# A change to a kernel

A Trainium2 kernel in raw Bass. Each change is traced through the code before it is run; then its result is given, and at the end why.

## The inputs

From the reference program:

~~~python
D_MODEL = 1024
BATCH = 1
SEQ = 256
DEPTH = 2
EPS = 1e-6
CHUNK = 128
RET_HEADS = 4
RET_DK = 256
RET_DV = 512
RET_QK = RET_HEADS * RET_DK
RET_V = RET_HEADS * RET_DV
ROPE_BASE = 10000.0
SSD_INNER = 2 * D_MODEL
SSD_HEADDIM = 64
SSD_HEADS = SSD_INNER // SSD_HEADDIM
SSD_GROUPS = 4
SSD_HPG = SSD_HEADS // SSD_GROUPS
SSD_STATE = 128
SSD_CONV = 4
SSD_BC = SSD_GROUPS * SSD_STATE
SSD_CONV_CH = SSD_INNER + 2 * SSD_BC
D_FF = -(-8 * D_MODEL // (3 * 256)) * 256
IN_SIZES = (RET_QK, RET_QK, RET_V, RET_V, SSD_INNER, SSD_CONV_CH, SSD_HEADS, D_MODEL, D_MODEL)
D_IN = sum(IN_SIZES)
GRID_W = 64
CTX_LEN = 256
N_HEADS = 8
Q_LORA = 256
KV_LORA = 128
QK_NOPE = 64
QK_ROPE = 32
V_HEAD = 64
ATT_WIDTH = N_HEADS * V_HEAD
ATT_SCALE = (QK_NOPE + QK_ROPE) ** -0.5
Q_BLOCK = 128
FOURIER_WIDTH = 256
POOL_WINDOWS = (2, 4, 8, 16)
POOL_GROUP = 64
POOL_WIDTH = POOL_GROUP * len(POOL_WINDOWS)
N_BRANCH = 3
PEER_HEADS = 8
N_KEYS = 128
N_EXPERTS = N_KEYS * N_KEYS
def setup_inputs(seed=0):
    out = dict(first_inputs(seed))
    for name, value in second_inputs(seed + 1).items():
        if name != "x":
            out[name + "_2"] = value
    return out
def setup_inputs(seed=0):
    import zlib
    import numpy as np
    out = dict(_drawn_inputs(seed))
    spreads = {}
    factors = {'d_skip': 4.579,
     'ssd_norm_w': 3.056,
     'ctx_2': 3.904,
     'b_mod_2': 3.782,
     'norm1_g_2': 6.611,
     'norm2_g_2': 35.968,
     'b_gate_2': 8.0,
     'q_norm_g_2': 8.0,
     'kv_norm_g_2': 8.0,
     'pool_scale_2': 8.0,
     'final_g_2': 8.335}
    for name, (base, spread) in spreads.items():
        noise = np.random.default_rng([zlib.crc32(name.encode()), seed]).standard_normal(out[name].shape)
        drawn = base * np.exp(spread * noise) if base else spread * noise
        out[name] = __import__('jax').numpy.asarray(drawn.astype(out[name].dtype))
    for name, factor in factors.items():
        out[name] = (out[name] * factor).astype(out[name].dtype)
    return out
~~~

## The kernel

This version passes the check below. Parts that the changes do not touch are left out, as marked.

~~~python
from contextlib import ExitStack
import concourse.bass as bass
from concourse import mybir
import numpy as np
P = 128
EPS = 1e-6
F32 = mybir.dt.float32
U32 = mybir.dt.uint32
ALU = mybir.AluOpType
ACT = mybir.ActivationFunctionType
AX = mybir.AxisListType
COLS = [("nmix", 8), ("nffn", 8), ("snw", 16), ("cw", 96), ("cb", 24),
        ("qg", 2), ("kvg", 1), ("psc", 2), ("bg", 24)]
NCOL = sum(n for _, n in COLS)
ROWS = [("dtb", 32), ("alog", 32), ("dsk", 32)]
ATT_SCALE = 96 ** -0.5
GELU_C = 0.7978845608028654
class Queue:
    def __init__(self, eng, sem):
        self.eng, self.sem, self.count, self.seen = eng, sem, 0, {}
    def wait(self, *tokens):
        for sem, value in tokens:
            if self.seen.get(sem.name, 0) < value:
                self.eng.wait_ge(sem, value)
                self.seen[sem.name] = value
    def __call__(self, issue, *tokens):
        self.wait(*tokens)
        issue(self.eng).then_inc(self.sem, 1)
        self.count += 1
        return (self.sem, self.count)
    def quiet(self, issue, *tokens):
        self.wait(*tokens)
        issue(self.eng)
    @property
    def last(self):
        return (self.sem, self.count)
class Lane:
    def __init__(self, sem):
        self.sem, self.count = sem, 0
    def start(self, q, issue, *tokens):
        q.wait(*tokens)
        issue(q.eng).then_inc(self.sem, 16)
        self.count += 16
        return (self.sem, self.count)
class Slot:
    def __init__(self, ap, lane=None):
        self.ap, self.lane, self.free, self.full = ap, lane, (), ()
class Ring:
    def __init__(self, slots):
        self.slots, self.at = slots, 0
    def take(self):
        s = self.slots[self.at % len(self.slots)]
        self.at += 1
        return s
class Arena:
    def __init__(self, base, start, size):
        self.base, self.start, self.size, self.at = base, start, size, 0
    def get(self, n, shape=None, parts=P):
        assert self.at + n <= self.size, (self.at, n, self.size)
        o = self.start + self.at
        self.at += n
        ap = self.base[0:parts, o:o + n]
        if shape is not None and len(shape) == 2:
            ap = ap.rearrange("p (a b) -> p a b", a=shape[0])
        elif shape is not None and len(shape) == 3:
            ap = ap.rearrange("p (a b c) -> p a b c", a=shape[0], b=shape[1])
        return ap
class Env:
    def __init__(self, wring, psums, q):
        self.wring, self.psums, self.q = wring, psums, q
def build(nc, t, out):
    ctx = ExitStack()
    with ctx:
        BIG_N = 53184
        big = ctx.enter_context(nc.sbuf_tensor("big", [P, BIG_N], F32))
        banks = [ctx.enter_context(nc.psum_tensor(f"bank{i}", [P, 512], F32))[:, :] for i in range(8)]
        def sem(name):
            return ctx.enter_context(nc.semaphore(name))
        PE = Queue(nc.tensor, sem("s_pe"))
        V = Queue(nc.vector, sem("s_v"))
        S = Queue(nc.scalar, sem("s_s"))
        G = Queue(nc.gpsimd, sem("s_g"))
        SP = Queue(nc.sync, sem("s_sp"))
        lane_c = Lane(sem("d_c"))
        lane_st = Lane(sem("d_st"))
        mods = nc.dram_tensor("mods", [2, 2, 6, 1024], F32, kind="Internal").ap()
        whole = Arena(big, 0, BIG_N)
# ... lines 88 to 93 left out
        X = whole.get(2048, (2, 1024))
        C = whole.get(2048, (2, 1024))
        KC = whole.get(2048, (8, 256), parts=96)
        VC = whole.get(1024, (2, 512))
        small = whole.get(64)
        smallb = whole.get(64)
        A0 = whole.at
        A_SIZE = 27648
        B0 = A0 + A_SIZE
        B_SIZE = BIG_N - B0
        col = {}
# ... lines 105 to 122 left out
        for dst, src in consts:
            cst = lane_c.start(SP, lambda e: e.dma_start(dst, src))
        ones_ok = V(lambda e: e.memset(ones, 1.0))
        prep = []
# ... lines 127 to 131 left out
        for q in (PE, V, S, G):
            q.wait(*ready)
        def join(*queues):
            tokens = [PE.last, V.last, S.last, G.last]
            for q in queues or (PE, V, S, G):
                q.wait(*tokens)
            return tokens
        def weights(env, src, n, *more):
            s = env.wring.take()
            ap = s.ap[:, 0:n]
            s.full = s.lane.start(env.q, lambda e: e.dma_start(ap, src), *s.free, *more)
            return s
        def mm(o, lhsT, rhs, start, stop, *tokens):
            PE.quiet(lambda e: e.matmul(o, lhsT, rhs, start=start, stop=stop), *tokens)
        def mm_end(o, lhsT, rhs, start, stop, *tokens):
            return PE(lambda e: e.matmul(o, lhsT, rhs, start=start, stop=stop), *tokens)
        def group(o, pairs, *tokens):
            n = len(pairs)
            for i, (a, b) in enumerate(pairs):
                f = mm_end if i == n - 1 else mm
                r = f(o, a, b, i == 0, i == n - 1, *tokens)
            return r
        def by_token(env, w, wt, hT, hT_ok, n=256, off=0):
            ps = env.psums.take()
            o = ps.ap[:, 0:2 * n].rearrange("p (t n) -> p t n", t=2)
            for tt in range(2):
                done = group(o[:, tt, :], [(hT[:, k, tt * P:tt * P + P], wt[:, k, off:off + n])
                                           for k in range(hT.shape[1])], w.full, *hT_ok, *ps.free)
            return ps, o, done
        def by_channel(env, w, wt, hT, hT_ok, m=2, off=0):
            ps = env.psums.take()
            o = ps.ap[:, 0:m * 256].rearrange("p (m t) -> p m t", m=m)
            for i in range(m):
                done = group(o[:, i, :], [(wt[:, k, off + i * P:off + i * P + P], hT[:, k, :])
                                          for k in range(hT.shape[1])], w.full, *hT_ok, *ps.free)
            return ps, o, done
        def bc(ap, n):
            return ap.unsqueeze(2).to_broadcast([ap.shape[0], ap.shape[1], n])
        def bcm(ap, m):
            return ap.unsqueeze(1).to_broadcast([ap.shape[0], m, ap.shape[1]])
        def rstd(sm, ss_ok, n, mul, add):
            a = V(lambda e: e.tensor_scalar(sm[:, 4:4 + n], sm[:, 0:n], mul, add, ALU.mult, ALU.add), *ss_ok)
            return G(lambda e: e.tensor_tensor(sm[:, 8:8 + n], sm[:, 4:4 + n],
                                               sm[:, 12:13].to_broadcast([P, n]), ALU.pow), a)
        V(lambda e: e.memset(small, -0.5))
        half = V(lambda e: e.memset(smallb, -0.5))
        G.wait(half)
        def sumsq(sm, src, dump, i, *tokens):
            return S(lambda e: e.activation(dump, src, ACT.Square, accum_out=sm[:, i:i + 1]), *tokens)
        def transposed(env, blocks, dst, src_ok, dst_free, scale=None, eng=None):
# ... lines 182 to 184 left out
            for i, b in enumerate(blocks):
                issue = (lambda e: e.transpose(o[:, i, :], b, ident))
                if i == n - 1:
                    done = PE(issue, *src_ok, *ps.free)
                else:
                    PE.quiet(issue, *src_ok, *ps.free)
            if scale is not None:
                r = V(lambda e: e.tensor_tensor(dst, o, bc(scale, P), ALU.mult), done, *dst_free)
            elif eng is V:
                r = V(lambda e: e.tensor_copy(dst, o), done, *dst_free)
            else:
                r = S(lambda e: e.copy(dst, o), done, *dst_free)
            ps.free = (r,)
            return r
        def first_block(env, env2, envy):
            ar = Arena(big, A0, A_SIZE)
            hT = ar.get(2048, (8, 256))
            wslots = [Slot(ar.get(2048), Lane(sem(f"wa{i}"))) for i in range(3)]
# ... lines 203 to 207 left out
            MT = ar.get(2048, (8, 256))
# ... lines 209 to 218 left out
            lc = Lane(sem("d_ca"))
            lc.start(SP, lambda e: e.dma_start(rmask.rearrange("p a b -> p (a b)"), t["rmask"]))
            ca = lc.start(SP, lambda e: e.dma_start(rope.rearrange("p a b -> p (a b)"), t["rope"]))
            for q in (V, S):
                q.wait(ca)
            sm = small
            def norm_to_hT(scale_cols, x_ok, free):
                for tt in range(2):
                    ss = sumsq(sm, X[:, tt, :], hn[:, tt, :], tt, *x_ok, *free)
                r = rstd(sm, (ss,), 2, 1.0 / 1024, EPS)
                for tt in range(2):
                    h = V(lambda e: e.tensor_scalar(hn[:, tt, :], X[:, tt, :], sm[:, 8 + tt:9 + tt], None,
                                                    ALU.mult), r, ss)
                    for g in range(2):
                        ok = transposed(env2, [hn[:, tt, (4 * g + i) * P:(4 * g + i + 1) * P] for i in range(4)],
                                        hT[:, 4 * g:4 * g + 4, tt * P:(tt + 1) * P], (h,), free,
                                        scale=scale_cols[:, 4 * g:4 * g + 4])
                return ok
            for l in range(2):
                free = join()
                hT_ok = (norm_to_hT(col[l, "nmix"], (), free),)
                yield
                nblk = [0]
                def chunk():
                    w = weights(env, t["w1"][l, nblk[0]], 2048)
                    nblk[0] += 1
                    return w, w.ap.rearrange("p (k n) -> p k n", k=8)
# ... lines 246 to 248 left out
                D = [dts[:, i, :] for i in range(10)]
# ... lines 250 to 270 left out
                for c in range(2):
                    done = mm_end(ps.ap[:, 32 * c:32 * c + 32], umask, la[:, c, :], True, True, la_ok, *ps.free)
                done = mm_end(ps.ap[:, 64:96], ones, la[:, 0, :], True, True)
                acs = d32[7]
                a = V(lambda e: e.tensor_copy(D[7], ps.ap[:, 0:64]), done)
# ... lines 276 to 299 left out
                def swish2(o, done, ps, dst, dst_free):
                    h = th.take()
                    b = S(lambda e: e.activation(h.ap, o, ACT.Tanh, scale=0.5), done, *h.free)
                    r = V(lambda e: e.scalar_tensor_tensor(dst, h.ap, 1.0, o, ALU.add, ALU.mult), b, *dst_free)
                    ps.free = h.free = (r,)
                    return r
# ... lines 306 to 312 left out
                YT = area[:, 0:16, :]
                y_ok = []
                def group_inputs(g, got):
# ... lines 316 to 326 left out
                    for i in range(2):
# ... lines 328 to 330 left out
                        got["z_ok"] = swish2(o, done, ps, zs.ap[:, :, 256 * i:256 * i + 256], zs.free)
                        c, ct, a, _, n = got["turn"].pop(0)
                        for tt in range(2):
                            got["xs_ok"] = transposed(
# ... lines 335 to 340 left out
                def group_heads(g, got):
# ... lines 342 to 344 left out
                    BT, CT = qk[:, g, :], qk[:, 4 + g, :]
                    mm(ps.ap[:, 0:256], BT[:, 0:128], CT, True, True, *BC_ok, *ps.free)
                    done = mm_end(ps.ap[:, 256:384], BT[:, 128:256], CT[:, 128:256], True, True)
                    cb2 = cb.ap.rearrange("p a b -> p (a b)")
                    V(lambda e: e.tensor_tensor(cb2[:, 0:128], ps.ap[:, 0:128], umask, ALU.mult), done, *cb.free)
# ... lines 350 to 354 left out
                    for j in range(0, 10, 2):
                        for h, d, a in before:
                            x0, x1 = xs.ap[:, 0, 64 * h:64 * h + 64], xs.ap[:, 1, 64 * h:64 * h + 64]
                            mm(yp[0].ap[:, 64 * h:64 * h + 64], d.ap[:, 0, :], x0, True, True,
                               a, xs_ok, *yp[0].free, *yp[1].free)
                            mm(yp[1].ap[:, 64 * h:64 * h + 64], d.ap[:, 1, :], x0, True, False)
                            done = mm_end(yp[1].ap[:, 64 * h:64 * h + 64], d.ap[:, 2, :], x1, False, True)
                            d.free = (done,)
                        if j == 8:
# ... lines 364 to 366 left out
                        for jj in range(2):
                            for c in range(2):
                                h = 8 * g + j + jj
                                done = mm_end(pa.ap[:, 256 * jj + 128 * c:256 * jj + 128 * c + 128],
                                              la[:, c, h:h + 1].to_broadcast([P, P]), umask,
                                              True, True, la_ok, *pa.free)
                        pa_ok = done
                        dd = [dec.take() for _ in range(2)]
# ... lines 375 to 440 left out
                def head_qk(h, got):
                    half = qk[:, 4 * (h % 2):4 * (h % 2) + 4, :]
                    hfree = ssd_done if h < 2 else sc_done[h - 2]
                    qk_ok = []
                    for i in range(2):
# ... lines 446 to 460 left out
                def head_inputs(h, got):
                    yield from head_qk(h, got)
                    yield from head_vg(got)
                def head_products(h, got):
                    half, vs, gs = got["half"], got["vs"], got["gs"]
                    ps = env2.psums.take()
                    Q, K = half[:, 0:2, :], half[:, 2:4, :]
# ... lines 468 to 478 left out
                    yp = [envy.psums.take() for _ in range(2)]
                    d0 = mm_end(yp[0].ap[:, :], s.ap[:, 0, :], vs.ap[:, 0, :], True, True, s_ok, got["v_ok"],
                                *yp[0].free)
                    mm(yp[1].ap[:, :], s.ap[:, 1, :], vs.ap[:, 0, :], True, False, *yp[1].free)
                    d1 = mm_end(yp[1].ap[:, :], s.ap[:, 2, :], vs.ap[:, 1, :], False, True)
                    s.free = (d1,)
                    for tt, dd in ((0, d0), (1, d1)):
# ... lines 486 to 503 left out
                gots = [{"turn": []} for _ in range(8)]
                yield from group_inputs(0, gots[0])
                for g in range(4):
                    nxt = group_inputs(g + 1, gots[g + 1]) if g < 3 else head_vg(gots[4])
                    yield from beside(nxt, 4, group_heads(g, gots[g]), 6)
                def merge(first, y_ok):
                    for i in range(4):
# ... lines 511 to 516 left out
                        for m in range(2):
                            n = 2 * i + m
                            w = weights(env, t["wro"][l, 0 if first else 1, n], 2048)
                            wk = w.ap.rearrange("p (k n) -> p k n", k=16)
                            ps = env.psums.take()
# ... lines 522 to 524 left out
                            if first:
                                r = V(lambda e: e.scalar_tensor_tensor(MT[:, n, :], s.ap[:, m, :], 1.0,
                                                                       ps.ap[:, 0:256], ALU.add, ALU.mult),
                                      done, s_ok)
                            else:
                                c = tmp.take()
                                r = V(lambda e: e.scalar_tensor_tensor(c.ap[:, 0:256], s.ap[:, m, :], 1.0,
# ... lines 532 to 540 left out
                last_merge = []
                yield from merge(True, y_ok)
                ssd_done = (PE.last, V.last, S.last)
                yield from head_qk(0, gots[4])
                for h in range(4):
                    nxt = head_inputs(h + 1, gots[5 + h]) if h < 3 else iter(())
                    yield from beside(nxt, 6, head_products(h, gots[4 + h]), 3)
                yield from merge(False, ry_ok)
                for i in range(4):
                    w = weights(env, t["wo"][l, i], 2048)
# ... lines 551 to 555 left out
                yield
                free = join()
                hT_ok = (norm_to_hT(col[l, "nffn"], (x_ok,), free),)
                yield
# ... lines 560 to 595 left out
                yield
            free = join()
            fl = Lane(sem("d_fn"))
            fw = MT.rearrange("p a b -> p (a b)")[:, 0:1024]
            f_ok = fl.start(SP, lambda e: e.dma_start(fw, t["fnorm"][0].to_broadcast([P, 1024])), *free)
            full_norm(sm, X, hn, fw, f_ok)
        def beside(a, na, b, nb):
            live = [[a, na, 0], [b, nb, 0]]
            while live:
                w = min(live, key=lambda w: (w[2] + 0.5) / w[1])
                step = next(w[0], "over")
                if step == "over":
                    live.remove(w)
                else:
                    w[2] += 1
                    yield step
        def full_norm(sm, X, dump, fw, f_ok):
            for tt in range(2):
                ss = sumsq(sm, X[:, tt, :], dump[:, tt, :], tt, V.last)
            r = rstd(sm, (ss,), 2, 1.0 / 1024, EPS)
            for tt in range(2):
                a = V(lambda e: e.scalar_tensor_tensor(X[:, tt, :], X[:, tt, :], sm[:, 8 + tt:9 + tt], fw,
                                                       ALU.mult, ALU.mult), r, f_ok)
            return a
        def modulation(env, ar):
# ... lines 621 to 650 left out
            mod_ok.extend(stored[-2:])
            for q in (SP, G):
                q.wait(*stored[-2:])
        mod_ok = []
        def modulate(env, sm, ar, X, l, vec, which, gname, h, hT):
# ... lines 656 to 675 left out
        def low_rank(env, sm, w, hT, hT_ok, n, off, wt, tmp, dst, gcols):
            ps, o, done = by_token(env, w, wt, hT, hT_ok, n=n, off=off)
            for tt in range(2):
                ss = sumsq(sm, o[:, tt, :], tmp[:, tt, :], tt, done)
            r = rstd(sm, (ss,), 2, 1.0 / n, EPS)
            for tt in range(2):
                a = V(lambda e: e.tensor_scalar(tmp[:, tt, :], o[:, tt, :], sm[:, 8 + tt:9 + tt], None, ALU.mult),
                      r, ss)
                ps.free = (a,)
                ok = transposed(env, [tmp[:, tt, i * P:i * P + P] for i in range(n // P)],
                                dst[:, :, tt * P:tt * P + P], (a,), (), scale=gcols)
            return ok
        def rotated(env, ap, n, ap_ok, cs, tmp):
            ps = env.psums.take()
            o = ps.ap[0:96, 0:256 * n].rearrange("p (n t) -> p n t", n=n)
            done = mm_end(o, pmat, ap, True, True, ap_ok, *ps.free)
            a = V(lambda e: e.tensor_tensor(tmp, o, bcm(cs[:, 1, :], n), ALU.mult), done, V.last)
            ps.free = (a,)
            b = V(lambda e: e.tensor_tensor(ap, ap, bcm(cs[:, 0, :], n), ALU.mult), done)
            return V(lambda e: e.tensor_tensor(ap, ap, tmp, ALU.add), a, b)
        def keys_values(env, sm, ar, l, hT, K, Vv, cs):
            ckn = ar.get(256, (2, 128))
            ckvT = ar.get(256, (1, 256))
            rt = ar.get(512, (2, 256), parts=96) if cs is not None else None
            w = weights(env, t["wkv"][l], 8 * 160)
            wt = w.ap[:, 0:1280].rearrange("p (k n) -> p k n", k=8)
            ok = low_rank(env, sm, w, hT, env.hT_ok, P, 0, wt, ckn, ckvT, col[l, "kvg"])
            ps = env.psums.take()
            done = group(ps.ap[64:96, 0:256], [(wt[:, k, 128:160], hT[:, k, :]) for k in range(8)], *ps.free)
            w.free = (done,)
            if cs is None:
                r = S(lambda e: e.copy(K[64:96, :, :], bcm(ps.ap[64:96, 0:256], 8)), done)
                ps.free = (r,)
            else:
                z = V(lambda e: e.memset(rt[:, 0, :], 0.0))
                a = V(lambda e: e.tensor_copy(rt[64:96, 0, :], ps.ap[64:96, 0:256]), done, z)
                ps.free = (a,)
                a = rotated(env, rt[:, 0:1, :], 1, a, cs, rt[:, 1:2, :])
                r = S(lambda e: e.copy(K[64:96, :, :], bcm(rt[64:96, 0, :], 8)), a)
            yield
            w = weights(env, t["wukv"][l], 1024)
            for h in range(0, 8, 2):
                ps = env.psums.take()
                o = ps.ap[0:64, :].rearrange("p (n t) -> p n t", n=2)
                for i in range(2):
                    done = mm_end(o[:, i, :], w.ap[:, 64 * (h + i):64 * (h + i) + 64], ckvT[:, 0, :], True, True,
                                  w.full, ok, *ps.free)
                r2 = S(lambda e: e.copy(K[0:64, h:h + 2, :], o), done)
                ps.free = (r2,)
            for tt in range(2):
                ps = env.psums.take()
                done = mm_end(ps.ap[:, :], ckvT[:, 0, tt * P:tt * P + P], w.ap[:, 512:1024], True, True, *ps.free)
                r3 = V(lambda e: e.tensor_copy(Vv[:, tt, :], ps.ap[:, :]), done)
                ps.free = (r3,)
            w.free = (done,)
            yield
            env.kv_ok = (r, r2, r3)
        def mixer(env, sm, ar, l, hT, X, vec, rope_on, tk):
            cs = None
            if rope_on:
                cs = ar.get(512, (2, 256), parts=96)
                ck = env.rl.start(env.q, lambda e: e.dma_start(cs.rearrange("p a b -> p (a b)"), t["cs"]), *tk)
                for q in (V,):
                    q.wait(ck)
                K = ar.get(2048, (8, 256), parts=96)
                Vv = ar.get(1024, (2, 512))
            else:
                K, Vv = KC, VC
            attT = ar.get(1024, (4, 256))
            mark = ar.at
            yield from keys_values(env, sm, ar, l, hT, K, Vv, cs)
            cqn = ar.get(512, (2, 256))
            cqT = ar.get(512, (2, 256))
            Q = ar.get(2048, (8, 256), parts=96)
# ... lines 750 to 770 left out
            w.free = (PE.last,)
            nk = 4 if rope_on else 2
            ao = None
            for tt in range(2):
                for h in range(8):
                    ps = env.psums.take()
                    qh = Q[:, h, tt * P:tt * P + P]
                    pairs = [KC, K] if rope_on else [K]
                    for i, kk in enumerate(pairs):
                        done = mm_end(ps.ap[:, 256 * i:256 * i + 256], qh, kk[:, h, :], True, True,
                                      q_ok, *env.kv_ok, *ps.free)
                    sc = ps.ap[:, 0:nk * P]
# ... lines 783 to 795 left out
                    ps = env.psums.take()
                    vals = [VC[:, 0, :], VC[:, 1, :]] + ([Vv[:, 0, :], Vv[:, 1, :]] if rope_on else [])
                    done = group(ps.ap[:, 0:64], [(pt.ap[:, i, :], vals[i][:, 64 * h:64 * h + 64])
                                                  for i in range(nk)], pt_ok, *ps.free)
# ... lines 800 to 804 left out
                aT = transposed(env, [att[:, tt, i * P:i * P + P] for i in range(4)],
                                attT[:, :, tt * P:tt * P + P], (at_ok,), ())
            tk = join()
            ar.at = mark
            zfT = ar.get(512, (2, 256))
            AB = ar.get(1024, (2, 512))
# ... lines 811 to 816 left out
            MT = ar.get(2048, (8, 256))
# ... lines 818 to 825 left out
            FC = w.ap[:, 0:1024].rearrange("p (k n) -> p k n", k=2)
            FL = w.ap[:, 1024:2048].rearrange("p (k s n) -> p k s n", k=2, s=2)
# ... lines 828 to 848 left out
            PM = w.ap.rearrange("p (k g n) -> p k g n", k=2, g=4)
# ... lines 850 to 860 left out
            for m in range(2):
                done = mm_end(ps.ap[:, 256 * m:256 * m + 256], w.ap[:, 128 * m:128 * m + 128], poT[:, m, :],
                              True, True, w.full, p_ok, *ps.free)
            w.free = (done,)
            o = ps.ap[:, :].rearrange("p (m t) -> p m t", m=2)
# ... lines 866 to 868 left out
            for c in range(4):
# ... lines 870 to 883 left out
                for b, (src, k0, n, ok) in enumerate(((attT, 0, 4, aT), (fT, 4, 2, f_ok), (pyT, 6, 2, py_ok))):
# ... lines 885 to 889 left out
                    dst = MT[:, 2 * c:2 * c + 2, :]
                    r = V(lambda e: e.scalar_tensor_tensor(dst if b == 0 else ty, sg[b], 1.0, o, ALU.add, ALU.mult),
                          done, s_ok[b], V.last)
                    ps.free = (r,)
# ... lines 894 to 903 left out
                                                       ALU.mult, ALU.mult), done, k2, V.last)
                ps.free = (a,)
                xc = X[:, :, 256 * i:256 * i + 256]
                a = V(lambda e: e.tensor_tensor(xc, xc, ty, ALU.add), a)
                yield
        def peer(env, sm, start, size, gslots, lanes, l, X, vec, side=None):
            roomy = side is not None
            ar = Arena(big, start, size)
            h2 = ar.get(2048, (2, 1024))
            act = ar.get(256, (2, 128))
            gat = ar.get(256, (2, 128))
            eix = ar.get(256, (2, 128)).bitcast(U32)
            iot = ar.get(16)
            gl = ar.get(128)
            k0 = env.rl.start(env.q, lambda e: e.dma_start(iot, t["iota16"]), V.last)
            mark = ar.at
            hT = ar.get(2048, (8, 256))
            m3 = ar.at
            yield from modulate(env, sm, ar, X, l, vec, 3, "norm2", h2, hT)
            join()
            ar.at = m3
            SC = ar.get(4096, (2, 2048))
            keys_at = ar.at
            keys = ar.get(2048, (16, 128))
            kk = env.rl.start(env.q, lambda e: e.dma_start(keys.rearrange("p a b -> p (a b)"), t["keys"][l]),
                              V.last, S.last)
            qts = Ring([Slot(ar.get(512, (2, 256))) for _ in range(2 if roomy else 1)])
            svs = [ar.get(256, (16, 16)) for _ in range(2)]
            sis = [ar.get(256, (16, 16)) for _ in range(2)]
            def best(src, vals, idx, *tokens):
                a = V(lambda e: e.max(vals[:, 0:8], src), V.last, *tokens)
                b = V(lambda e: e.max_index(idx[:, 0:8], vals[:, 0:8], src), a)
                a = V(lambda e: e.match_replace(src, vals[:, 0:8], src, -3.0e38), b)
                a = V(lambda e: e.max(vals[:, 8:16], src), a)
                V(lambda e: e.max_index(idx[:, 8:16], vals[:, 8:16], src), a)
            def best_halves(i, s_ok):
                for tt in range(2):
                    for hp in (2 * i, 2 * i + 1):
                        best(SC[:, tt, 128 * hp:128 * hp + 128], svs[tt][:, hp, :], sis[tt].bitcast(U32)[:, hp, :],
                             s_ok)
            before = None
            for i in range(8):
                w = weights(env, t["wpq"][l, i], 2048)
                ps, o, done = by_channel(env, w, w.ap.rearrange("p (k n) -> p k n", k=8), hT, env.hT_ok)
                w.free = (done,)
                qt = qts.take()
                q_ok = S(lambda e: e.copy(qt.ap, o), done, *qt.free)
                ps.free = (q_ok,)
                if before is not None:
                    best_halves(i - 1, before)
                ps = env.psums.take()
                o = ps.ap[:, :].rearrange("p (t n) -> p t n", t=2)
                for tt in range(2):
                    for m in range(2):
                        done = mm_end(o[:, tt, m * P:m * P + P], qt.ap[:, m, tt * P:tt * P + P],
                                      keys[:, 2 * i + m, :], True, True, q_ok, kk, *ps.free)
                qt.free = (done,)
                before = S(lambda e: e.copy(SC[:, :, 256 * i:256 * i + 256], o), done)
                ps.free = (before,)
                yield 10
            best_halves(7, before)
            join()
            wk = Arena(big, start + keys_at, 2048)
            cand = wk.get(2048, (8, 256))
            wk2 = Arena(big, start + mark, 2048)
            sf = wk2.get(256, (16, 16))
            tv = wk2.get(128, (8, 16))
            tp = wk2.get(128, (8, 16))
            ab = wk2.get(256, (2, 128))
            ia = wk2.get(256, (2, 128))
            tpu = tp.bitcast(U32)
            abu = ab.bitcast(U32)
            ix_ok = [None, None]
            def rank(tt):
                sv, siu = svs[tt], sis[tt].bitcast(U32)
                sv4 = sv.rearrange("p (h two) k -> p h two k", two=2)
                c4 = cand.rearrange("p h (i j) -> p h i j", i=16)
                V(lambda e: e.tensor_tensor(c4, sv4[:, :, 0, :].unsqueeze(3).to_broadcast([P, 8, 16, 16]),
                                            sv4[:, :, 1, :].unsqueeze(2).to_broadcast([P, 8, 16, 16]), ALU.add), V.last)
                for h in range(8):
                    best(cand[:, h, :], tv[:, h, :], tpu[:, h, :])
                    yield 1.7
                g3 = gat[:, tt, :].rearrange("p (h k) -> p h k", h=8)
                a = V(lambda e: e.tensor_tensor(g3, tv, tv[:, :, 0:1].to_broadcast([P, 8, 16]), ALU.subtract), V.last)
                ex = S(lambda e: e.activation(g3, g3, ACT.Exp), a)
                tp1 = tpu.rearrange("p h k -> p (h k)")
                V(lambda e: e.tensor_scalar(abu[:, 0, :], tp1, 4, None, ALU.logical_shift_right), a)
                a = V(lambda e: e.tensor_scalar(abu[:, 1, :], tp1, 15, None, ALU.bitwise_and))
                V(lambda e: e.tensor_copy(sf, siu), a)
                a = V(lambda e: e.tensor_copy(ia, abu))
                sf4 = sf.rearrange("p (h two) k -> p h two k", two=2)
                oh = cand.rearrange("p h (i j) -> p h i j", i=16)
                oh3 = cand.rearrange("p h (i j) -> p (h i) j", i=16)
                for s in range(2):
                    a = V(lambda e: e.tensor_tensor(oh3, bc(ia[:, s, :], 16), bcm(iot, 128), ALU.is_equal), a, k0)
                    a = V(lambda e: e.tensor_tensor(oh, oh, sf4[:, :, s, :].unsqueeze(2)
                                                    .to_broadcast([P, 8, 16, 16]), ALU.mult), a)
                    a = V(lambda e: e.tensor_reduce(ab[:, s, :], oh3, AX.X, ALU.add), a)
                    yield 6
                a = V(lambda e: e.scalar_tensor_tensor(ia[:, 0, :], ab[:, 0, :], 128.0, ab[:, 1, :],
                                                       ALU.mult, ALU.add), V.last)
                a = V(lambda e: e.tensor_scalar(ia[:, 0, :], ia[:, 0, :], float(16384 * l), None, ALU.add), a)
                ix_ok[tt] = V(lambda e: e.tensor_copy(eix[:, tt, :], ia[:, 0, :]), a)
                a = V(lambda e: e.tensor_reduce(sm[:, 32:40], g3, AX.X, ALU.add), ex)
                a = V(lambda e: e.tensor_scalar(sm[:, 32:40], sm[:, 32:40], 2.0, None, ALU.mult), a)
                a = V(lambda e: e.reciprocal(sm[:, 32:40], sm[:, 32:40]), a)
                a = V(lambda e: e.tensor_tensor(g3, g3, bc(sm[:, 32:40], 16), ALU.mult), a)
                yield 1
            yield from rank(0)
            if roomy:
                others = [rank(1), side]
            else:
                yield from rank(1)
                others = []
                join()
                ar.at = mark
            slots = [Slot(ar.get(1024), lanes[i]) for i in range(gslots)]
            rr = Ring(slots)
            def fetch(table, tt, k):
                s = rr.take()
                s.full = s.lane.start(G, lambda e: e.indirect_dma_start(
                    out=s.ap, out_offset=None, in_=table,
                    in_offset=bass.IndirectOffsetOnAxis(ap=eix[:, tt, k:k + 1], axis=0)), ix_ok[tt], *s.free)
                return s
            steps = [(kind, tt, k) for kind in range(2) for tt in range(2) for k in range(128)]
            ahead = []
            nxt = [0]
            def run_ahead():
                while nxt[0] < len(steps) and len(ahead) < gslots:
                    kind, tt, k = steps[nxt[0]]
                    if ix_ok[tt] is None:
                        return
                    ahead.append(fetch(t["pup"] if kind else t["pdown"], tt, k))
                    nxt[0] += 1
            acc_ok = {}
            for n, (kind, tt, k) in enumerate(steps):
                if tt == 1 and ix_ok[1] is None:
                    yield from others.pop(0)
                run_ahead()
                s = ahead.pop(0)
                if kind == 0:
                    a = V(lambda e: e.tensor_tensor_reduce(s.ap, s.ap, h2[:, tt, :], 1.0, 0.0, ALU.mult, ALU.add,
                                                           act[:, tt, k:k + 1]), s.full)
                    s.free = (a,)
                    if k == 127:
                        at = act[:, tt, :]
                        u = gl
                        a = V(lambda e: e.tensor_tensor(u, at, at, ALU.mult), V.last)
                        a = V(lambda e: e.tensor_scalar(u, u, 0.044715, 1.0, ALU.mult, ALU.add), a)
                        a = V(lambda e: e.tensor_tensor(u, u, at, ALU.mult), a)
                        a = S(lambda e: e.activation(u, u, ACT.Tanh, scale=GELU_C), a)
                        a = V(lambda e: e.scalar_tensor_tensor(u, u, 1.0, at, ALU.add, ALU.mult), a)
                        a = V(lambda e: e.tensor_tensor(at, u, gat[:, tt, :], ALU.mult), a)
                else:
                    w = act[:, tt, k:k + 1]
                    acc = h2[:, tt, :]
                    if k == 0:
                        a = V(lambda e: e.tensor_scalar(acc, s.ap, w, None, ALU.mult), s.full, V.last)
                    else:
                        a = V(lambda e: e.scalar_tensor_tensor(acc, s.ap, w, acc, ALU.mult, ALU.add), s.full,
                              acc_ok[tt])
                    acc_ok[tt] = a
                    s.free = (a,)
                run_ahead()
                if n % 8 == 7 and others:
                    if next(others[0], "over") == "over":
                        others.pop(0)
                yield 1.5
            for o in others:
                yield from o
            join()
            m5 = slots[0].ap
            k5 = env.rl.start(env.q, lambda e: e.dma_start(m5, mods[l, vec, 5:6, :].to_broadcast([P, 1024])),
                              V.last)
            for tt in range(2):
                a = V(lambda e: e.tensor_tensor(h2[:, tt, :], h2[:, tt, :], m5, ALU.mult), k5, V.last)
                a = V(lambda e: e.tensor_tensor(X[:, tt, :], X[:, tt, :], h2[:, tt, :], ALU.add), a)
            join()
        glanes = [Lane(sem(f"d_g{i}")) for i in range(16)]
        env_a = Env(None, Ring([Slot(banks[i]) for i in range(2)]), SP)
        env_y = Env(None, Ring([Slot(banks[i]) for i in range(2, 4)]), SP)
        env_a2 = Env(None, Ring([Slot(banks[i]) for i in range(4, 6)]), SP)
        env_b = Env(None, Ring([Slot(banks[i]) for i in range(6, 8)]), G)
        env_b.rl = Lane(sem("d_rl"))
        def context_stream():
            start = B0
            ar = Arena(big, start, B_SIZE)
            wb = [Slot(ar.get(2048), Lane(sem(f"wb{i}"))) for i in range(2)]
            env_b.wring = Ring(wb)
            mark = ar.at
            yield from modulation(env_b, ar)
            join()
            ar.at = mark
            yield from mix_phase(env_b, smallb, ar, 0, C, 1, False)
            join()
            yield from peer(env_b, smallb, start + mark, B_SIZE - mark, 9, glanes, 0, C, 1)
        def mix_phase(env, sm, ar, l, X, vec, rope_on):
            hT = ar.get(2048, (8, 256))
            mark = ar.at
            h = ar.get(2048, (2, 1024))
            yield from modulate(env, sm, ar, X, l, vec, 0, "norm1", h, hT)
            tk = join()
            ar.at = mark
            yield from mixer(env, sm, ar, l, hT, X, vec, rope_on, tk)
        def drain(gen):
            for _ in gen:
                pass
        STREAMS(first_block(env_a, env_a2, env_y), context_stream(), 0.95)
        join()
        env_x = Env(None, Ring([Slot(banks[i]) for i in range(6)]), SP)
        env_s = Env(None, Ring([Slot(banks[i]) for i in range(6, 8)]), SP)
        env_x.rl = Lane(sem("d_rx"))
        env_s.rl = Lane(sem("d_rs"))
        X_SIZE = BIG_N - A0
        ar = Arena(big, A0, X_SIZE)
        env_x.wring = env_s.wring = Ring([Slot(ar.get(2048), Lane(sem(f"wx{i}"))) for i in range(5)])
        xmark = ar.at
        SIDE = 8300
        def context_keys():
            ar = Arena(big, BIG_N - SIDE, SIDE)
            hT = ar.get(2048, (8, 256))
            mark = ar.at
            h = ar.get(2048, (2, 1024))
            yield from modulate(env_s, smallb, ar, C, 1, 1, 0, "norm1", h, hT)
            join()
            ar.at = mark
            yield from keys_values(env_s, smallb, ar, 1, hT, KC, VC, None)
        for l in range(2):
            ar.at = xmark
            SP.wait(*join())
            drain(mix_phase(env_x, small, ar, l, X, 0, True))
            SP.wait(*join())
            drain(peer(env_x, small, A0 + xmark, X_SIZE - xmark - SIDE, 11, glanes, l, X, 0,
                       side=iter(()) if l else context_keys()))
        SP.wait(*join())
        ar.at = xmark
        fw = ar.get(1024)
        dump = ar.get(2048, (2, 1024))
        f_ok = env_x.rl.start(SP, lambda e: e.dma_start(fw, t["fnorm"][1].to_broadcast([P, 1024])))
        a = full_norm(small, X, dump, fw, f_ok)
        k = lane_st.start(SP, lambda e: e.dma_start(out.rearrange("a (t p) d -> p (a t) d", p=P), X), a)
        SP.wait(k)
def STREAMS(a, b, pace):
    ta = tb = 0.0
    live = {"a": a, "b": b}
    while live:
        which = "b" if "b" in live and (tb <= ta * pace or "a" not in live) else "a"
        step = next(live[which], "over")
        if step == "over":
            del live[which]
        elif which == "a":
            ta += step or 7
        else:
            tb += step or 7
def constants():
    f = np.float32
    c = {"ident": np.eye(128, dtype=f)}
    i = np.arange(128)
    c["umask"] = (i[:, None] <= i[None, :]).astype(f)
    pm = np.zeros((96, 96), f)
    for b in (64, 80):
        for k in range(8):
            pm[b + 8 + k, b + k] = -1.0
            pm[b + k, b + 8 + k] = 1.0
    c["pmat"] = pm
    pos = np.arange(256)
    inv = (f(10000.0) ** (-np.arange(0, 16, 2, dtype=f) / f(16))).astype(f)
    cs = np.zeros((96, 2, 256), f)
    cs[0:64, 0] = 1.0
    for b, q in ((64, pos // 64), (80, pos % 64)):
        ang = (q.astype(f)[None, :] * inv[:, None]).astype(f)
        for o in (0, 8):
            cs[b + o:b + o + 8, 0] = np.cos(ang)
            cs[b + o:b + o + 8, 1] = np.sin(ang)
    c["cs"] = cs.reshape(96, 512)
    inv = (f(10000.0) ** (-np.arange(128, dtype=f) / f(128))).astype(f)
    ang = (pos.astype(f)[None, :] * inv[:, None]).astype(f)
    c["rope"] = np.concatenate([np.cos(ang), np.sin(ang)], 1).astype(f)
    lg = np.log(1.0 - 2.0 ** (-5.0 - np.arange(4)))
    rm = np.zeros((128, 4, 256))
    j, q = np.arange(128)[:, None], np.arange(256)[None, :]
    for h in range(4):
        rm[:, h] = np.where(q >= j, np.exp(lg[h] * np.maximum(q - j, 0)), 0.0) / 16.0
    c["rmask"] = rm.reshape(128, 1024).astype(f)
    k = np.arange(256)
    ph = 2 * np.pi * ((k[:, None] * k[None, :]) % 256) / 256
    cc, ss = np.cos(ph), np.sin(ph)
    fc = np.concatenate([cc, ss], 1).reshape(2, 128, 512).transpose(1, 0, 2).reshape(128, 1024)
    fl = np.stack([cc, -ss], 1) / 256.0
    fl = fl.reshape(2, 128, 2, 256).transpose(1, 0, 2, 3).reshape(128, 1024)
    c["dft"] = np.concatenate([fc, fl], 1).astype(f)
    pm = np.zeros((256, 4, 256))
    for g, w in enumerate((2, 4, 8, 16)):
        for to in range(256):
            lo, hi = max(to - w // 2, 0), min(to - w // 2 + w, 256)
            pm[lo:hi, g, to] += 1.0 / (hi - lo)
            pm[to, g, to] -= 1.0
    c["pool"] = pm.reshape(2, 128, 4, 256).transpose(1, 0, 2, 3).reshape(128, 2048).astype(f)
    c["iota16"] = np.tile(np.arange(16, dtype=f), (128, 1))
    return c
def chunks(w, n=256):
    L, K, N = w.shape
    return w.reshape(L, K // 128, 128, N // n, n).transpose(0, 3, 2, 1, 4).reshape(L, N // n, 128, K // 128 * n)
def columns(v):
    return v.reshape(2, -1, 128).transpose(0, 2, 1)
def layout(i):
    t = {}
    cat = np.concatenate
    w = i["w_in"]
    q, k, v, g, z, xbc, dt, gr, gs = np.split(w, np.cumsum([1024, 1024, 2048, 2048, 2048, 3072, 32, 1024]), axis=2)
    parts = [xbc[:, :, 2048:2560], xbc[:, :, 2560:3072]]
    for j in range(4):
        s = slice(512 * j, 512 * j + 512)
        parts += [xbc[:, :, s], z[:, :, s]]
    parts += [v[:, :, 0:512], g[:, :, 0:512], gs]
    for j in range(4):
        s, s2 = slice(256 * j, 256 * j + 256), slice(512 * j, 512 * j + 512)
        parts += [q[:, :, s], k[:, :, s]]
        if j:
            parts += [v[:, :, s2], g[:, :, s2]]
    parts += [gr]
    t["w1"] = chunks(cat(parts, 2))
    t["w1dt"] = dt.reshape(2, 8, 128, 32).transpose(0, 2, 1, 3).reshape(2, 128, 256)
    ro = np.stack([i["ssd_out"], i["ret_out"]], 1)
    t["wro"] = ro.reshape(2, 2, 16, 128, 8, 128).transpose(0, 1, 4, 3, 2, 5).reshape(2, 2, 8, 128, 2048)
    t["wo"] = chunks(i["w_o"])
    gu = i["w_gate_up"].reshape(2, 1024, 2, 22, 128).transpose(0, 1, 3, 2, 4).reshape(2, 1024, 5632)
    t["wgu"] = chunks(gu)
    t["wd"] = i["w_down"].reshape(2, 11, 2, 128, 1024).transpose(0, 1, 3, 2, 4).reshape(2, 11, 128, 2048)
    perm = cat([np.arange(2048, 3072), np.arange(2048)])
    cw = i["conv_w"][:, :, perm].reshape(2, 4, 24, 128).transpose(0, 3, 2, 1).reshape(2, 128, 96)
    cb = columns(i["conv_b"][:, perm])
    cols = {"nmix": columns(i["norm_mix_w"]), "nffn": columns(i["norm_ffn_w"]), "snw": columns(i["ssd_norm_w"]),
            "cw": cw, "cb": cb, "qg": columns(i["q_norm_g_2"]), "kvg": columns(i["kv_norm_g_2"]),
            "psc": columns(i["pool_scale_2"]), "bg": columns(i["b_gate_2"])}
    c = cat([cols[n] for n, _ in COLS], 2)
    t["cols"] = c.transpose(1, 0, 2).reshape(128, 2 * NCOL)
    t["rows"] = cat([i["dt_bias"], i["a_log"], i["d_skip"]], 1).reshape(1, 192)
    t["x"] = i["x"]
    t["ctx"] = i["ctx_2"]
    t["c2"] = np.stack([i["c_2"].reshape(8, 128), i["c_ctx_2"].reshape(8, 128)], 2).transpose(1, 0, 2).reshape(128, 16)
    t["bmod"] = i["b_mod_2"].reshape(2, 1, 6144)
    t["wmod"] = chunks(i["w_mod_2"])
    t["norm1"] = i["norm1_g_2"].reshape(2, 1, 1024)
    t["norm2"] = i["norm2_g_2"].reshape(2, 1, 1024)
    t["fnorm"] = np.stack([i["final_norm_w"], i["final_g_2"]], 0).reshape(2, 1, 1024)
    w = i["w_in_2"]
    t["wcq"] = chunks(w[:, :, 0:256])[:, 0]
    t["wkv"] = chunks(w[:, :, 256:416], 160)[:, 0]
    t["wzf"] = chunks(w[:, :, 416:672])[:, 0]
    t["wzp"] = chunks(w[:, :, 672:928])[:, 0]
    t["wzg"] = chunks(w[:, :, 928:4000]).reshape(2, 3, 4, 128, 2048)
    t["wuq"] = chunks(i["w_uq_2"], 768)[:, 0]
    ukv = i["w_ukv_2"].reshape(2, 128, 8, 2, 64).transpose(0, 1, 3, 2, 4)
    t["wukv"] = ukv.reshape(2, 128, 1024)
    t["woabc"] = chunks(cat([i["w_oa_2"], i["w_ob_2"], i["w_oc_2"]], 1))
    bd = np.zeros((2, 128, 2, 128), np.float32)
    for g in range(4):
        o = 64 * (g % 2)
        bd[:, o:o + 64, g // 2, o:o + 64] = i["w_grp_2"][:, g]
    t["wgrp"] = bd.reshape(2, 128, 256)
# ... lines 1265 to 1270 left out
def kernel(**inputs):
    import concourse.bacc as bacc
    from concourse.bass_utils import run_bass_kernel_spmd as run
    host = layout({k: np.asarray(v) for k, v in inputs.items()})
    host.update(constants())
    nc = bacc.Bacc("TRN2", target_bir_lowering=False, num_devices=1)
    arrays, t = {}, {}
    for name, a in host.items():
        a = np.ascontiguousarray(a)
        arrays[f"in_{name}"] = a
        t[name] = nc.dram_tensor(f"in_{name}", a.shape, F32, kind="ExternalInput").ap()
    out = nc.dram_tensor("out_0", (1, 256, 1024), F32, kind="ExternalOutput").ap()
# ... lines 1283 to 1286 left out
~~~

## The check

Each version is built for the chip and then run in the instruction-level simulator with its race detector on. The run must end, and the outputs must be finite and agree with the reference within bounds. A version can fail by a data race, a semaphore race, a deadlock, NaN or inf, wrong values, a read of memory that it has not written, or a refusal by the build. The simulator fills memory that was never written with NaN and refuses most reads of bytes that still belong to an earlier tile.

## Change 1, to the kernel above

~~~diff
--- before.py
+++ after.py
@@ -1011,6 +1011,8 @@
                 yield 1
             yield from rank(0)
             if roomy:
+                yield "alone"
+                join()
                 others = [rank(1), side]
             else:
                 yield from rank(1)
@@ -1108,8 +1110,6 @@
         def drain(gen):
             for _ in gen:
                 pass
-        STREAMS(first_block(env_a, env_a2, env_y), context_stream(), 0.95)
-        join()
         env_x = Env(None, Ring([Slot(banks[i]) for i in range(6)]), SP)
         env_s = Env(None, Ring([Slot(banks[i]) for i in range(6, 8)]), SP)
         env_x.rl = Lane(sem("d_rx"))
@@ -1128,13 +1128,16 @@
             join()
             ar.at = mark
             yield from keys_values(env_s, smallb, ar, 1, hT, KC, VC, None)
-        for l in range(2):
-            ar.at = xmark
-            SP.wait(*join())
-            drain(mix_phase(env_x, small, ar, l, X, 0, True))
-            SP.wait(*join())
-            drain(peer(env_x, small, A0 + xmark, X_SIZE - xmark - SIDE, 11, glanes, l, X, 0,
-                       side=iter(()) if l else context_keys()))
+        def x_stream():
+            yield from first_block(env_a, env_a2, env_y)
+            for l in range(2):
+                ar.at = xmark
+                SP.wait(*join())
+                yield from mix_phase(env_x, small, ar, l, X, 0, True)
+                SP.wait(*join())
+                yield from peer(env_x, small, A0 + xmark, X_SIZE - xmark - SIDE, 11, glanes, l, X, 0,
+                                side=iter(()) if l else context_keys())
+        STREAMS(x_stream(), context_stream(), 0.75)
         SP.wait(*join())
         ar.at = xmark
         fw = ar.get(1024)
@@ -1151,6 +1154,9 @@
         step = next(live[which], "over")
         if step == "over":
             del live[which]
+        elif step == "alone":
+            for _ in live.pop("b", ()):
+                pass
         elif which == "a":
             ta += step or 7
         else:
~~~

### Trace

1. The diff, hunk by hunk.
   - `peer`: the roomy branch gains `yield "alone"` and `join()` before `others = [rank(1), side]`. No buffer is named.
   - `STREAMS(first_block..., context_stream(), 0.95)` and the `join()` after it go. `env_x` (banks 0-5), `env_s` (banks 6-7), lanes `d_rx`, `d_rs`, `wx0..4` and `ar` at `A0` are now set up before any stream runs.
   - The loop over `l` moves into `x_stream`, after `first_block`. The pace becomes 0.75, so layers 0 and 1 of x can be issued beside the tail of `context_stream`.
   - `STREAMS` handles `"alone"` by exhausting stream b.

2. Python mechanics. `x_stream` assigns only `ar.at`, an attribute, so `ar` remains the closure's Arena; `context_stream` has its own local `ar`. The first `"alone"` reaches the new branch through `yield from`, after the test for "over" and before `step or 7`. `live.pop("b", ())` runs the context to its end. In layer 1, or if b has already ended, it yields `()`. The context's own `peer` has `side=None`, so `roomy` is false and it never yields "alone". With b gone, `"b" in live` is false and a is chosen. Closed.

3. Does the removed `join()` leave the first x work unordered after `first_block`? The generator ends after `full_norm`, and with no yield between comes `SP.wait(*join())`. `join` makes PE, V, S and G wait on the last token of each, and SP waits the same tokens. The `wx` slots cover `A0`..`A0+10240`, which the first block used; SP's first weight DMA there follows those waits. The `fw` DMA of `first_block` is consumed by V through `f_ok`. Closed.

4. SBUF: which words of `big` can x touch while the context still lives at `B0 = A0+27648`? Offsets from `A0`, before "alone":
   - `xmark` = 5*2048 = 10240. `hT` to 12288, `h` to 14336, then `modulate`'s temporaries.
   - `mixer`: from 12288, `cs` 12800, `K` 14848, `Vv` 15872, `attT` 16896. `keys_values` adds 256+256+512 = 17920. `cqn`, `cqT`, `Q` end at 20992. That leaves 6656 words for the buffers in left-out lines.
   - second half: back to 16896; `zfT` 17408, `AB` 18432, `MT` 2048 more, plus left-out allocations.
   
   The hidden part can be bounded by the context's run of the same code. The context `peer`, not roomy, needs 2960+2048+4096+2048+512+512+512 = 12688 words. `B_SIZE` = 53184 - A0 - 27648 = 25536 - A0, and the printed allocations before `A0` are already 7296, so `B_SIZE - 4096` is at most 14144 and, with the constants unseen, smaller. Constants of `ident`, `umask`, `pmat`, `ones`, the 366 columns and 192 rows would add about 1000, giving roughly 13100.
   
   The context mixer holds 2048+1024 before `mark`, so its second half uses at most about 10000 words; the same amount from 16896 ends near 26900, below 27648. In the first half its 6656 printed words leave about 6450 hidden; from 20992 that ends near 27440. Rope-only temporaries in the left-out lines could add to this, but the bound is the maximum, not the likely size. The Arena's own assert checks `X_SIZE` only, so an overrun would be silent. This remains open, with modest risk.

5. x `peer` before "alone", from 10240: `h2` to `gl` give 2960, `hT` 5008, `SC` 9104, `keys` 11152, two `qts` 12176, `svs` 12688, `sis` 13200. The end is 23440, under 27648. `rank(0)` works in `wk` at `keys_at` and `wk2` at `mark`, inside that range. The eleven `slots` come after "alone": 13200+11264 = 24464, so 34704 from `A0`, past `B0`. `context_keys` also lies in B. Both follow the exhausted context and the new `join()`, and the gather is issued on G, which `join` makes wait. Closed by `yield "alone"` and `join()`.

6. KC and VC: x's layer-0 attention reads `KC[:, h, :]` and `VC`, and `env_x.kv_ok` names only x's own K and V. Who writes them first? The context mixer, through `K, Vv = KC, VC`, on S and V. Is that issued before x's attention? Context runs while `tb <= 0.75*ta`. Its `peer` alone weighs 8*10 + 2*(8*1.7+12+1) + 512*1.5, about 900. The modulation is left out; 48 weight chunks at 7 each would be about 340, then a few steps reach KC.
   
   The two-layer first block was paced at 0.95 against the whole context, so its weight would be near 1400; 0.75 of that is about 1050, well beyond KC. That rests on an estimate, since many yields are unseen. Given the issue order, `join()` at the start of x's layer and `tk = join()` in `mix_phase` make PE wait on S.last and V.last, which cover KC and VC. Probable, closed by those joins.
   
   C: `context_keys` reads it only as `side`, after "alone". Layer 1's KC and VC are written by `context_keys` after x's layer-0 attention, with PE ahead of the `join()`. Closed.

7. `mods` in DRAM: x's `modulate` loads on SP. `modulation` ends with `for q in (SP, G): q.wait(*stored[-2:])`, issued far earlier by the same estimate. The body is left out.

8. PSUM: x takes banks 0-5, the context 6-7. `env_s` takes 6-7 with empty `free`, but only as `side`, after `join()` makes PE wait for the context's last readers. The Trainium skill on PSUM makes a bank shared by two engines at once an error; here the live sets are disjoint. Closed.

9. Semaphores. x uses `d_rx` and `wx*` on SP; the context uses `d_rl` and `wb*` on G. `glanes` are shared: context lanes 0-8, x lanes 0-10. The Trainium skill on DMA warns that two DMAs in flight on one semaphore can satisfy a wait early. The context's gathers are all consumed by V and `join` before x's first `fetch`, because `slots` follow "alone". Closed.

10. Scratch and tokens. x uses `small`, the context `smallb`; `context_keys` takes `smallb` only after the context ends. `V.last` tokens under interleaving name a later instruction of the same queue, so they cover more. Every wait names a token already issued, and each issuing queue is in order, so no cycle can form, even with G holding gathers while x's `pow` queues behind them. In `rank`, `sf`'s copy, between `abu` and `ia`, waits on `a`, the token of the last `abu` write; no yield lies between them. Closed.

11. Tail. `SP.wait(*join())` still precedes `fw`, and `out` waits on `a`. Closed.

12. Weighing. No fault is established. The riskiest new access is x's gather slots and `context_keys` crossing `B0`, closed by `yield "alone"` followed by `join()`; next is the early read of KC, ordered by `join()` if the pacing estimate holds. Residual risk lies in the unseen mixer allocations against 27648. The forecast is a pass.

Verdict before the run: it passes the check (chance of passing: 82 in 100).

### Result

The version failed with a data race.

~~~text
RaceCondition: Single-core race (core 0)
WRITE(big) without proper synchronization with prior op WRITE(big) that updates d_g5 to 848, but this WRITE only waited on d_g5 >= 816. Both are SDMA packets (numbered per (queue, engine) ring, over the whole run, in the order their producers registered them): prior is packets on SWDGE queue 0 (qPoolDynamic) engines 0,1,2,3,4,5,6,7,8,9,10,11,12,13,14,15 (#582 on engine 0); current is packets on HWDGE queue of SP (qSPDynamicHW) engines 0,1,2,3,4,5,6,7,8,9,10,11,12,13,14,15 (#269 on engine 0): different DMA queues, and nothing but a waited semaphore orders packets across queues. Remedy: wait the [cut]
Prior Instruction I-14531 :  PL DMACopy out=[dt.float32@big_set+48154:[[53184, 128], [1, 1024]]] in=[dt.float32@in_pup_set:[[1024, 32768], [1, 1024]], dt.uint32@big_set+42851:[[53184, 128], [1, 1]], R[Pool_last_index_14529]] queue=qPoolDynamic mode=Copy oob_is_err=True cce_op=AluOpType.bypass single_packet=False ant_dge_precooked=False  update:S[d_g5]+=16
Current Instruction I-16254 :  SP DMACopy out=[dt.float32@big_set+48980:[[53184, 128], [1, 1024]]] in=[dt.float32@in_norm1_set+1024:[[0, 128], [1, 1024]]] queue=qSPDynamicHW mode=Copy oob_is_err=True cce_op=AluOpType.bypass single_packet=False ant_dge_precooked=True  update:S[d_rs]+=16
~~~

## Trying a fix

The prior write is a context gather from `pup`: with `B0` = 35978, slot 5 is 35978+4096+2960+5*1024 = 48154, and step 473 is the 53rd on `d_g5`, hence 848. The current write is `context_keys`' `norm1` load at 44884+2048+2048 = 48980, inside that slot's 1024 words; SP had only 816. Python order is right: `yield "alone"` issues all of the context first. But the added bare `join()` holds only PE, V, S and G, while `env_s` loads through SP. Trace step 5 took that `join()` as enough. The removed `SP.wait(*join())` calls had ordered SP after the context. SP must wait for V's last reads, hence for all gathers; the handover covers every later load there. The other printed handovers of space to SP wait already. The message's remedy is cut.

~~~diff
--- before.py
+++ after.py
@@ -1013,5 +1013,5 @@
             if roomy:
                 yield "alone"
-                join()
+                SP.wait(*join())
                 others = [rank(1), side]
             else:
~~~

V consumes each context gather through `s.full`, so SP waiting on V's last token covers 848 and the slot's readers before 48980 is written. All awaited tokens are already issued and depend on no later SP instruction, so no cycle forms. No space is added: x's eleven slots end at 43034, below 44884. Left-out mixer buffers and the early KC and `mods` reads remain risks, though the run got as far as `context_keys`. A pass is likely. Chance of passing: 86 in 100.

The patched version passed the check.

The run confirms that the added SP wait closes the race; the patched version was not run on a chip. The patch cures the fault. In layer 1 it makes SP wait although the side is empty. One wording needs correction: "The removed `SP.wait(*join())` calls" were not removed but moved into `x_stream`, where the context is no longer all issued before those of layer 0.

## Why change 1 failed

The rule comes from the body of `join`: it makes wait only the queues it is given or its default four, so ordering a queue outside them needs a wait of its own. Before the change, `SP.wait(*join())` stood after the whole context stream.

A chip could be harmed: the Trainium skill on DMA says issue on different queues gives no order, so either write may land last, spoiling expert rows or the norm1 row.

The trace in hindsight. Step 5 went wrong. It noted that "`context_keys` also lies in B", then closed with "Both follow the exhausted context and the new `join()`", checking only the gathers on G. Step 3 itself had used `SP.wait(*join())` to bring SP in. The printed sizes already laid the side region over part of the context's gather slots: those start 7056 words past `B0` and run 9216 words, and with step 4's estimate of about 13100 for `B_SIZE - 4096` they reach nearly the end of `big`.

Step 12 repeated the false closing by naming `join()` as the line that protects `context_keys`. Step 8's use of `join()` holds for banks, because PE is among the queues that wait. Step 6's order for KC rests on an estimate of pacing; `join()` orders only what has already been issued.

Two smaller slips did not decide the case. Step 1 said that layer 1 of x can be issued beside the tail of `context_stream`, but the `"alone"` of layer 0 exhausts the context first. Step 4 counted 366 columns, where `2 * NCOL` is 362; its rounded estimates are unaffected.

To carry over. When a phase barrier is moved or added, list which queues it makes wait and match them against every queue that issues writes into the reused memory. A queue outside that list, here SP, must be ordered after the old accesses by some other wait, at the barrier or through the tokens of its own load.
